# A change to a kernel

A Trainium2 kernel in raw Bass. Each change is traced through the code before it is run; then its result is given, and at the end why.

## The inputs

From the reference program:

~~~python
D_MODEL = 1024
BATCH = 1
SEQ = 512
DEPTH = 2
CHUNK = 64
Q_BLOCK = 128
EPS = 1e-6
NEG_INF = -1e30
MLA_HEADS = 8
QK_NOPE = 64
QK_ROPE = 32
V_HEAD = 64
Q_LORA = 256
KV_LORA = 128
ROPE_THETA = 10000.0
MLA_WIDTH = MLA_HEADS * V_HEAD
POOL_WINDOWS = (2, 4, 8, 16)
POOL_GROUPS = 4
POOL_GROUP_DIM = 64
POOL_WIDTH = POOL_GROUPS * POOL_GROUP_DIM
POOL_MAX_WIN = 16
SGU_BLOCK = 128
SGU_GROUPS = 4
SGU_GROUP_DIM = 64
SGU_WIDTH = SGU_GROUPS * SGU_GROUP_DIM
CONV_K = 3
CONV_WIDTH = 256
N_BRANCH = 4
D_FF = ((8 * D_MODEL + 3 * 256 - 1) // (3 * 256)) * 256
IN_SIZES = (Q_LORA, KV_LORA, QK_ROPE, POOL_WIDTH, SGU_WIDTH, SGU_WIDTH,
            CONV_WIDTH, CONV_WIDTH, CONV_WIDTH, N_BRANCH * D_MODEL)
IN_WIDTH = sum(IN_SIZES)
N_A = DEPTH // 2
N_B = DEPTH - N_A
LEFT_CHUNKS = 8
BAND = (LEFT_CHUNKS + 1) * CHUNK
PAD = LEFT_CHUNKS * CHUNK
D_RNN = D_MODEL
LRU_BLOCKS = 8
LRU_BW = D_RNN // LRU_BLOCKS
CONV_W = 4
LRU_C = 8.0
N_HEADS = 16
HEAD_DIM = D_MODEL // N_HEADS
def setup_inputs(seed=0):
    out = dict(first_inputs(seed))
    for name, value in second_inputs(seed + 1).items():
        if name != "x":
            out[name + "_2"] = value
    return out
def setup_inputs(seed=0):
    import zlib
    import numpy as np
    out = dict(_drawn_inputs(seed))
    spreads = {}
    factors = {'g_cq': 6.738,
     'g_ckv': 4.102,
     'a_norm_2': 4.298,
     'a_conv_b_2': 3.94,
     'a_b_gate_2': 8.0,
     'kv_norm_2': 8.0,
     'k_norm_2': 8.0,
     'b_norm_2': 8.0,
     'b_q_norm_2': 8.0,
     'b_rel_bias_2': 8.0}
    for name, (base, spread) in spreads.items():
        noise = np.random.default_rng([zlib.crc32(name.encode()), seed]).standard_normal(out[name].shape)
        drawn = base * np.exp(spread * noise) if base else spread * noise
        out[name] = __import__('jax').numpy.asarray(drawn.astype(out[name].dtype))
    for name, factor in factors.items():
        out[name] = (out[name] * factor).astype(out[name].dtype)
    return out
~~~

## The kernel

This version passes the check below. Parts that the changes do not touch are left out, as marked.

~~~python
import concourse.bass as bass
from concourse import mybir
from contextlib import ExitStack
F32 = mybir.dt.float32
F32R = mybir.dt.float32r
ALU = mybir.AluOpType
ACT = mybir.ActivationFunctionType
AX = mybir.AxisListType
P = 128
S = 512
D = 1024
DT = D // P
# ... lines 13 to 18 left out
UNIT = 8 * P
WSLOTS = 4
# ... lines 21 to 26 left out
U_IN, U_SLOTS, U_YA, U_OUT = 18, 6 * H1 - 1, DT // 2, DT
U_FFN = 2 * FT + DT * len(CHUNKS)
U_LAYER = U_IN + U_SLOTS + U_YA + U_OUT + U_FFN
# ... lines 30 to 36 left out
U_K, U_V, U_Q, U_O = DT, 8, DT, DT
U_SECOND = U_AIN + U_AGATE + U_AOUT + U_MLP + U_K + U_V + U_Q + U_O + U_MLP
NU = L1 * U_LAYER + U_SECOND
B2 = L1 * U_LAYER
# ... lines 41 to 50 left out
NORMS = {}
# ... lines 52 to 56 left out
    NORMS[_n] = (len(NORMS), _base, _pbase, _t, _pe)
# ... lines 58 to 61 left out
SPLIT, SRC, _at, _src = {}, {}, 0, 0
# ... lines 63 to 67 left out
    SPLIT[_n], SRC[_n] = _at, _src
    _at += _t
    _src += _t * _v
XDONE = {"post_mix0": 0, "post_ffn0": 8, "post_mix1": 16, "post_ffn1": 24, "a_out": 32, "mlp0": 40, "b_out": 48, "mlp1": 56}
def build(nc, xT, w_all, vecs, cossin, win_fix, pool_w, sgu_wT, sgu_b, sgu_g, bias2, outT):
# ... lines 73 to 81 left out
    KB = 1024
    X = at("X", [P, DT, S], F32, room(16 * KB))
    w_hi = at("w_hi", [P, WSLOTS, UNIT], F32R, room(WSLOTS * 4 * KB))
    ow = room(WSLOTS * 4 * KB)
    w_raw = at("w_raw", [P, WSLOTS, UNIT], F32, ow)
    w_lo = at("w_lo", [P, WSLOTS, UNIT], F32R, ow)
# ... lines 88 to 134 left out
    ACC = at("ACC", [P, S], F32, og)
    SQ = at("SQ", [P, 2, S], F32, og + 2 * KB)
# ... lines 137 to 141 left out
    ones = at("ones", [P, P], F32, room(512))
# ... lines 143 to 154 left out
    with ctx:
        ps = ctx.enter_context(nc.psum_tensor("ps", [P, 8, S], F32))
        def sem(n):
            return ctx.enter_context(nc.semaphore(n))
        w_loaded = [sem(f"w_loaded{i}") for i in range(WSLOTS)]
        w_hi_ready, w_lo_ready, w_used, unit_out = sem("w_hi_ready"), sem("w_lo_ready"), sem("w_used"), sem("unit_out")
        w_lo_half = sem("w_lo_half")
        consts_loaded, consts_made = sem("consts_loaded"), sem("consts_made")
        x_loaded = [sem(f"x_loaded{k}") for k in range(DT)]
# ... lines 164 to 170 stand in the diff
        src_ready = sem("src_ready")
        hi_ready = sem("hi_ready")
        lo_ready = sem("lo_ready")
        chain = sem("chain")
        a_chain = sem("a_chain")
        part_mm, out_free = sem("part_mm"), sem("out_free")
        br_mm, br_act, br_vec = sem("br_mm"), sem("br_act"), sem("br_vec")
        s_ready, max_ready, exp_done, s_free = sem("s_ready"), sem("max_ready"), sem("exp_done"), sem("s_free")
        p_ready, t_done, pt_a, pt_v, pv_done = sem("p_ready"), sem("t_done"), sem("pt_a"), sem("pt_v"), sem("pv_done")
        sig_done = sem("sig_done")
        merged, merged_hi, merged_lo = sem("merged"), sem("merged_hi"), sem("merged_lo")
        f_lin, f_act = sem("f_lin"), sem("f_act")
        lru_act, lru_vec = sem("lru_act"), sem("lru_vec")
        lru_mm, lru_sig, lru_tanh, lru_exp = sem("lru_mm"), sem("lru_sig"), sem("lru_tanh"), sem("lru_exp")
        rec_tap, lru_sq = sem("rec_tap"), sem("lru_sq")
        lru_sum, lru_root, gelu_done = sem("lru_sum"), sem("lru_root"), sem("gelu_done")
        eps_ready = sem("eps_ready")
        post_inv, post_turned = sem("post_inv"), sem("post_turned")
        hn_sq, hn_mm, hn_mean, hn_root, hn_inv, hn_row, hn_turned, hn_done = (
            sem("hn_sq"), sem("hn_mm"), sem("hn_mean"), sem("hn_root"), sem("hn_inv"), sem("hn_row"), sem("hn_turned"), sem("hn_done"))
        inv_ready, scaled_done = sem("inv_ready"), sem("scaled_done")
        bias_loaded = sem("bias_loaded")
        stored = sem("stored")
# ... lines 194 to 222 left out
        def first_units(l):
            u = l * U_LAYER
            return dict(win=u, slots=u + U_IN, ya=u + U_IN + U_SLOTS, out=u + U_IN + U_SLOTS + U_YA,
                        ffn=u + U_IN + U_SLOTS + U_YA + U_OUT)
# ... lines 227 to 235 left out
            return Kn if h % 2 else Kh
        YA0 = N_OUT1 - DT
        def turned1(h):
            return probs if h % 2 else probsT
        def bank(o):
            return 4 + (o + 3) % 4
# ... lines 242 to 247 stand in the diff
        UM0 = UAO + U_AOUT
        UK = UM0 + U_MLP
        UVV = UK + U_K
        UQ = UVV + U_V
        UO = UQ + U_Q
        UM1 = UO + U_O
        block = ctx.enter_context(nc.Block())
        @block.sync
        def _(eng):
            eng.dma_start(V[:], vecs).then_inc(consts_loaded, 16)
            eng.dma_start(w_raw[:, 0, :], w_all[0]).then_inc(w_loaded[0], 16)
            for k in range(DT):
                eng.dma_start(X[:, k, :], xT[k * P:(k + 1) * P, :]).then_inc(x_loaded[k], 16)
            for s in range(1, WSLOTS):
                eng.dma_start(w_raw[:, s, :], w_all[s]).then_inc(w_loaded[s], 16)
            eng.dma_start(CS[:], cossin).then_inc(tables_loaded, 16)
            eng.dma_start(winfix[:], win_fix).then_inc(tables_loaded, 16)
            with eng.Fori(1, NU // WSLOTS) as i:
                for s in range(WSLOTS):
                    eng.wait_ge(w_used, i * WSLOTS + (s - WSLOTS + 1))
                    eng.dma_start(w_raw[:, s, :], w_all[bass.ds(i * WSLOTS + s, 1)].rearrange("o p n -> (o p) n")).then_inc(w_loaded[s], 16)
            for k in range(DT):
                eng.wait_ge(x_done, XDONE["mlp1"] + k + 1)
                eng.dma_start(outT[k * P:(k + 1) * P, :], X[:, k, :]).then_inc(stored, 16)
            eng.wait_ge(stored, 16 * DT)
        @block.gpsimd
        def _(eng):
            made = [0]
            def make(ins):
                made[0] += 1
                ins.then_inc(consts_made, 1)
                eng.wait_ge(consts_made, made[0])
# ... lines 280 to 285 left out
            make(eng.memset(ones64[64:128, 64:128], 1.0))
            for rows, value, lo in ((Qh[96:128, :], 1.0, 0), (Kh[96:128, :], NEG, 64)):
                make(eng.memset(rows, value))
                make(eng.affine_select(out=rows, in_=rows, compare_op=ALU.is_ge, fill=0.0, base=-lo,
                                       pattern=[[1, S]], channel_multiplier=-P))
                make(eng.affine_select(out=rows, in_=rows, compare_op=ALU.is_ge, fill=0.0, base=lo + 63,
                                       pattern=[[-1, S]], channel_multiplier=P))
            def low(u, s):
                eng.wait_ge(w_hi_ready, u + 1)
                nc.gpsimd.tensor_tensor(w_lo[:, s, 0:UNIT // 2], w_raw[:, s, 0:UNIT // 2], f(w_hi[:, s, 0:UNIT // 2]),
# ... lines 296 to 304 stand in the diff
                eng.wait_ge(hi_ready, SPLIT["att2"] + h + 1)
                nc.gpsimd.tensor_tensor(of_tiles(Y_lo, h // 2, h), scaled2(h), f(of_tiles(Y_hi, h // 2, h)), ALU.subtract).then_inc(lo_ready, 1)
                if h in (4, 7):
                    low(UO + 2 + (h > 4), 2 + (h > 4))
            with eng.Fori(UO // WSLOTS + 1, NU // WSLOTS) as i:
                for s in range(WSLOTS):
                    low(i * WSLOTS + s, s)
        @block.scalar
        def _(act):
            def split_weights(u, c):
                if isinstance(u, int) and u >= NU:
                    return
                act.wait_ge(w_loaded[c % WSLOTS], (u - (c % WSLOTS)) * (16 // WSLOTS) + 16)
                nc.scalar.activation(w_hi[:, c % WSLOTS, :], w_raw[:, c % WSLOTS, :], ACT.Copy).then_inc(w_hi_ready, 1)
            def tick(u, c=None):
                split_weights(u + AHEAD, (u if c is None else c) + AHEAD)
            def norm_tile(name, src, ready, k, split, dst):
                n, b, pb, t, on_pe = NORMS[name]
                if ready is x_loaded:
                    act.wait_ge(x_loaded[k], 16)
                else:
                    act.wait_ge(ready[0], ready[1] + k + 1)
# ... lines 327 to 333 stand in the diff
                    act.wait_ge(sq_added, b + k - 1)
                nc.scalar.activation(SQ[:, (b + k) % 2, :], src(k), ACT.Square).then_inc(sq_ready, 1)
                if split:
                    nc.scalar.activation(dst(k), src(k), ACT.Copy, scale=v(name, k)).then_inc(hi_ready, 1)
            def norm(name, src, ready, d, split=None, dst=None, meanwhile=None, by_token=False, after=None):
                n, b, pb, t, on_pe = NORMS[name]
                for k in range(t):
                    norm_tile(name, src, ready, k, split, dst)
                    if after:
                        after(k)
                norm_root(name, d, meanwhile, by_token)
            def norm_root(name, d, meanwhile=None, by_token=False):
                n, b, pb, t, on_pe = NORMS[name]
                if meanwhile:
                    meanwhile()
                act.wait_ge(ssum_ready, n + 1)
                if not on_pe:
                    act.wait_ge(sq_added, b + t)
                if by_token:
                    nc.scalar.activation(st[:, 1, 8:12], ps[:, 7, 0:4], ACT.Sqrt, bias=v("eps"), scale=1.0 / d).then_inc(std_ready, 1)
                    return
                nc.scalar.activation(SQ[:, 0 if on_pe else (b + t) % 2, :], ps[:, 7, :], ACT.Sqrt, bias=v("eps"), scale=1.0 / d).then_inc(std_ready, 1)
# ... lines 356 to 362 left out
            H_dst = lambda k: H_hi[:, k, :]
# ... lines 364 to 444 left out
            for l in range(L1):
                U = first_units(l)
                w0 = U["win"]
                def layer_tables():
                    for dst, src in ((poolw, pool_w), (sguw, sgu_wT), (sgub, sgu_b), (sgug, sgu_g)):
                        act.dma_start(dst[:], src[l]).then_inc(layer_loaded, 16)
                if l:
# ... lines 452 to 459 stand in the diff
                        act.wait_ge(x_loaded[k], 16)
                        nc.scalar.activation(H_hi[:, k, :], X[:, k, :], ACT.Copy, scale=v("pre_mix0", k)).then_inc(hi_ready, 1)
                    split_weights(1, 1)
                    norm("pre_mix0", lambda k: X[:, k, :], x_loaded, D, meanwhile=lambda: (tick(w0 + 1), tick(w0 + 2), layer_tables()),
                         after=lambda k: tick(U["win"]) if k == 3 else None)
                for u in range(w0 + 2 if l else w0 + 3, w0 + 4):
                    tick(u)
                norm(f"cq{l}", lambda k: A[:, k, :], (unit_out, w0), 256, True, lambda k: C_hi[:, k, :], lambda: tick(w0 + 4))
# ... lines 468 to 503 left out
                def post_square(name, u0, k):
                    norm_tile(name, lambda k: Dn[:, k, :], (unit_out, u0), k, None, None)
                def post_root(name):
                    nc.scalar.activation(hn[:, 0, 0:1], ones[:, 0:1], ACT.Sqrt)
                    norm_root(name, D, by_token=True)
                for k in range(1, U_OUT):
                    tick(U["out"] + k)
                    post_square(f"post_mix{l}", U["out"], k - 1)
# ... lines 512 to 518 stand in the diff
                    for j in range(size):
                        e = off + j + l * FT
                        for q in range(2):
                            if 2 * j + q >= ticked:
                                tick(u0 + 2 * j + q if i is None else i * 24 + (u0 + 2 * j + q), u0 + 2 * j + q)
                        e = e if i is None else i * 8 + e
                        act.wait_ge(f_lin, e + 1)
                        nc.scalar.activation(fb[:, j % 2, :], fa[:, j % 2, :], ACT.Silu).then_inc(f_act, 1)
                        act.wait_ge(src_ready, e + (1 + SRC[f"ffn{l}"] - l * FT))
                        nc.scalar.activation(Y_hi[:, j, :], XS[:, j % 2, :], ACT.Copy).then_inc(hi_ready, 1)
                    for m in range(DT):
                        tick(u0 + 2 * size + m if i is None else i * 24 + (u0 + 2 * size + m), u0 + 2 * size + m)
                        if last and m:
                            post_square(f"post_ffn{l}", U["ffn"] + U_FFN - DT, m - 1)
                ffn(8, 0, U["ffn"], 0, 4)
                ffn(8, 0, U["ffn"], 1)
                if l == 0:
                    act.wait_ge(lru_vec, 1)
                    nc.scalar.activation(sp[:, 8:16], sp[:, 0:8], ACT.Exp).then_inc(lru_act, 1)
                    act.wait_ge(lru_act, 1)
                    nc.scalar.activation(sp[:, 16:24], sp[:, 8:16], ACT.Ln, bias=1.0).then_inc(lru_act, 1)
                ffn(6, 16, U["ffn"] + 48, None, 0, True)
# ... lines 541 to 547 stand in the diff
            def gates(q):
                if q % 2:
                    act.wait_ge(w_used, U_GATE[q // 2] + 1)
                else:
                    act.wait_ge(lru_mm, q // 2 + 1)
                for n in (2 * q, 2 * q + 1):
# ... lines 554 to 557 left out
            def tap(k):
                act.wait_ge(unit_out, U_REC[k] + 1)
# ... lines 560 to 579 left out
            def lru_hi(k):
                act.wait_ge(src_ready, SRC["lru"] + k + 1)
# ... lines 582 to 640 left out
            def mlp(n, U0):
# ... lines 642 to 644 left out
                def quarter(i, first, last):
                    for j in range(8):
# ... lines 647 to 649 left out
                        act.wait_ge(w_used, u + 1)
# ... lines 651 to 667 left out
            def head_raw(i, u, b, dst, scale):
                act.wait_ge(w_used, u + 1)
# ... lines 670 to 681 left out
            act.wait_ge(sq_added, NORMS["mlp1"][1])
# ... lines 683 to 691 left out
            for u in range(UVV + 1, UVV + 8):
                tick(u)
                if u >= UVV + 5:
                    for k in range(2 * (u - UVV - 5), 2 * (u - UVV - 5) + 2):
                        act.wait_ge(w_used, u)
                        nc.scalar.activation(H_hi[:, k, :], X[:, k, :], ACT.Copy, scale=v("b_norm", k)).then_inc(hi_ready, 1)
            act.wait_ge(w_used, UVV + 8)
            for k in (6, 7):
                nc.scalar.activation(H_hi[:, k, :], X[:, k, :], ACT.Copy, scale=v("b_norm", k)).then_inc(hi_ready, 1)
# ... lines 701 to 718 left out
        def _(pe):
            MM = nc.tensor.matmul
            def three(out, wh, wl, xh, xl, start, stop):
                MM(out, wh, xh, start=start, stop=False)
                MM(out, wh, xl, start=False, stop=False)
                return MM(out, wl, xh, start=False, stop=stop)
            def unit(u, c, out, xh, xl, tiles, free, ready=None, squares=None, step=1, made=lo_ready):
                pe.wait_ge(w_lo_ready, u + 1)
                if free is not None:
                    pe.wait_ge(unit_out, free)
                s = c % WSLOTS
                for k in range(tiles):
                    if squares:
                        squares(k)
                    if ready is not None:
# ... lines 734 to 765 stand in the diff
            Mh, Ml = (lambda k: M_hi[:, k, :]), (lambda k: M_lo[:, k, :])
# ... lines 767 to 787 stand in the diff
            def keep_awake(n):
                for _ in range(n):
# ... lines 790 to 800 stand in the diff
                for j in range(4):
                    m = MM(ps[:, 6, j * P:(j + 1) * P], st[:, 0, 8 + j:9 + j].to_broadcast([P, P]), ident[:], start=True, stop=True)
                m.then_inc(post_turned, 1)
                keep_awake(6)
            def turn(probs_of, at, done):
                col = [0, 0, 0, 256]
# ... lines 807 to 856 left out
            def o_tile(k):
                s = UO % WSLOTS
                if k == 0:
                    pe.wait_ge(w_lo_ready, UO + 1)
                    pe.wait_ge(s_free, H2)
                pe.wait_ge(lo_ready, SPLIT["att2"] + 2 * (k + 1))
# ... lines 863 to 884 left out
            def project(l, u, o, keys):
                pe.wait_ge(w_lo_ready, u + 1)
                s = u % WSLOTS
                for out, c, tiles in ((o, 0, (0, 1)), (o + 1, 2 * P, (2,)))[:1 + keys]:
# ... lines 889 to 893 left out
                    m.then_inc(w_used if c or not keys else part_mm, 1)
            def slot(l, h):
# ... lines 896 to 901 left out
                else:
                    pe.wait_ge(unit_out, first_units(l)["slots"] - 1)
# ... lines 904 to 914 left out
                pe.wait_ge(w_lo_ready, u + 1)
                if h == 0:
                    pe.wait_ge(lo_ready, SPLIT[f"conv{l}"] + 2)
                for y in range(3):
# ... lines 919 to 923 left out
                    m.then_inc(w_used if y == 2 else part_mm, 1)
                if h < H1 - 1:
                    project(l, U["qk"], O["q"], h % 2)
                if h % 2:
                    pe.wait_ge(pt_a, g + 1)
                    pe.wait_ge(pt_v, g + 1)
                    if h > 1:
                        pe.wait_ge(lo_ready, SPLIT[f"att{l}"] + h // 2)
                    values(h - 1)
                gate(0)
            def attended(l):
                for q in range(U_YA):
                    u = first_units(l)["ya"] + q
                    pe.wait_ge(w_lo_ready, u + 1)
                    for e in range(2):
                        o = YA0 + 2 * q + e
                        freed(l, o)
                        for k in range(4):
                            if q == 0 and e == 0:
                                pe.wait_ge(lo_ready, SPLIT[f"att{l}"] + k + 1)
                            c0 = (4 * e + k) * P
                            m = three(ps[:, bank(o), :], w_hi[:, u % 4, c0:c0 + P], w_lo[:, u % 4, c0:c0 + P], Y_hi[:, k, :], Y_lo[:, k, :], k == 0, k == 3)
                        m.then_inc(w_used if e else part_mm, 1)
            pe.wait_ge(consts_made, 6)
            for _ in range(20):
                MM(ps[:, 5, 0:P], ones64[:], ident[:], start=True, stop=True)
            pe.wait_ge(consts_made, 12)
            for l in range(L1):
# ... lines 952 to 959 stand in the diff
                    norm("pre_mix0")
                    gemm(w0 + 3, 2, Hh, Hl)
                norm(f"cq{l}")
                gemm(w0 + 5, 2, Hh, Hl)
                norm(f"ckv{l}")
                gemm(w0 + 7, 3, Hh, Hl)
                pe.wait_ge(unit_out, w0 + 8)
# ... lines 967 to 974 left out
                pe.wait_ge(std_ready, NORMS[f"ckv{l}"][0] + 1)
# ... lines 976 to 987 left out
                pe.wait_ge(lo_ready, SPLIT[f"pool{l}"] + 2)
# ... lines 989 to 991 left out
                pe.wait_ge(w_lo_ready, u + 1)
                pe.wait_ge(out_free, N_OUT1 * l + 2)
                for i in range(4):
                    t = slice(i * P, (i + 1) * P)
                    o = ps[:, bank(2 + i), :]
                    MM(o, C_hi[:, 2, t], w_hi[:, u % 4, 0:S], start=True, stop=False)
                    MM(o, C_hi[:, 2, t], w_lo[:, u % 4, 0:S], start=False, stop=False)
                    m = MM(o, C_lo[:, 2, t], w_hi[:, u % 4, 0:S], start=False, stop=True)
                m.then_inc(w_used, 1)
                for h in range(H1):
                    slot(l, h)
                attended(l)
                uo = U["out"]
# ... lines 1005 to 1011 stand in the diff
                        unit(u, u0 + j, ps[:, (u0 + j) % 4, :], Hh, Hl, 8, u - 3)
                    for m in range(8):
# ... lines 1014 to 1024 stand in the diff
                if n < 4:
                    pe.wait_ge(unit_out, U_REC[4 + (n - B2) % 4] + 1)
                else:
                    pe.wait_ge(gelu_in, n - 3)
                unit(U_GELU[n], U_GELU[n], ps[:, n % 4, :], Hh, Hl, 8, None)
            def gates(q):
                u = U_GATE[q // 2]
                pe.wait_ge(w_lo_ready, u + 1)
                if q:
                    pe.wait_ge(lru_sig, q)
                else:
                    pe.wait_ge(std_ready, NORMS["a_norm"][0] + 1)
                    pe.wait_ge(src_ready, SRC["rec"] + 4)
                for n in (2 * q, 2 * q + 1):
                    pe.wait_ge(lo_ready, SPLIT["rec"] + n + 1)
                    for e in range(2):
# ... lines 1041 to 1047 stand in the diff
            gates(1)
            rec_unit(7)
            gelu_unit(0)
            gates(2)
            gelu_unit(1)
# ... lines 1053 to 1059 stand in the diff
                    for j in range(8):
                        unit(i * 16 + (U0 + j), U0 + j, ps[:, (U0 + j) % 4, :], Hh, Hl, 8, i * 16 + (U0 + j - 3),
                             SPLIT[f"mlp_in{n}"] if first and j == 0 else None)
                        if first and j == 0:
                            norm(f"mlp{n}")
                    for m in range(8):
                        c = U0 + 8 + m
                        unit(i * 16 + c, c, ps[:, c % 4, :], Yh, Yl, 8, i * 16 + (c - 3), None if m else i * 8 + SPLIT[f"mlp{n}"])
# ... lines 1068 to 1087 left out
            def between(i, at=4):
                def one(k):
                    if k == at:
                        if i % 8 >= 2:
                            head_turn(i - 2)
                        if i % 8:
                            head_sums(i - 1)
                return one
            unit(UK, UK, ps[:, UK % 4, :], Hh, Hl, 8, UK - 3, SPLIT["kv_norm"])
            n, b, pb, t, on_pe = NORMS["kv_norm"]
            pe.wait_ge(sq_added, b + t)
            pe.wait_ge(std_ready, n)
            for j in range(4):
                m = MM(ps[:, 7, j:j + 1], ACC[:, j * P:(j + 1) * P], ones[:, 0:1], start=True, stop=True)
            m.then_inc(ssum_ready, 1)
# ... lines 1103 to 1106 left out
            for half in range(2):
                for q in range(4):
                    u = UVV + 4 * half + q
                    pe.wait_ge(w_lo_ready, u + 1)
# ... lines 1111 to 1115 left out
                    for k in range(2):
# ... lines 1117 to 1123 left out
                        for i in range(4):
                            t = slice(i * P, (i + 1) * P)
                            first, last = q == 0 and k == 0, q == 3 and k == 1
# ... lines 1127 to 1130 left out
                    m.then_inc(w_used, 1)
            for t in range(8):
                if t == 0:
                    pe.wait_ge(unit_out, UVV + 4)
                elif t == 1:
                    pe.wait_ge(unit_out, UVV + 8)
# ... lines 1137 to 1148 left out
            o_tile(7).then_inc(w_used, 1)
# ... lines 1150 to 1152 left out
        def _(dve):
# ... lines 1154 to 1170 left out
            def out_of(u):
                dve.sem_inc(unit_out, 1)
            def add_squares(name, k):
                n, b, pb, t, on_pe = NORMS[name]
                dve.wait_ge(sq_ready, b + k + 1)
                if k == 0:
                    i = VE.tensor_copy(ACC[:], SQ[:, (b + k) % 2, :])
                else:
                    i = VE.tensor_tensor(ACC[:], ACC[:], SQ[:, (b + k) % 2, :], ALU.add)
                i.then_inc(sq_added, 1)
                dve.wait_ge(sq_added, b + k + 1)
            def root(name, dst):
                n, b, pb, t, on_pe = NORMS[name]
                dve.wait_ge(std_ready, n + 1)
                return VE.reciprocal(dst, SQ[:, 0 if on_pe else (b + t) % 2, :])
            def lo_gain(split, k, src, gain, hi, lo):
                dve.wait_ge(hi_ready, SPLIT[split] + k + 1)
                VE.scalar_tensor_tensor(lo, src, gain, f(hi), ALU.mult, ALU.subtract).then_inc(lo_ready, 1)
                dve.wait_ge(lo_ready, SPLIT[split] + k + 1)
# ... lines 1190 to 1309 left out
            def slot(l, h):
# ... lines 1311 to 1329 left out
                for y in range(3):
                    dve.wait_ge(sig_done, l * 4 * DT + 4 * h + y + 1)
                    if y == 2:
                        dve.wait_ge(w_used, U["bcd"] + 1)
# ... lines 1334 to 1344 left out
            def attended(l):
                def low(m):
                    dve.wait_ge(merged_hi, l * DT + m + 1)
                    VE.tensor_tensor(M_lo[:, m, :], XS[:, m % 2, :], f(M_hi[:, m, :]), ALU.subtract).then_inc(merged_lo, 1)
                    dve.wait_ge(merged_lo, l * DT + m + 1)
                for m in range(DT):
                    u = first_units(l)["ya"] + m // 2
                    dve.wait_ge(sig_done, l * 4 * DT + 4 * m + 4)
                    if m % 2:
                        dve.wait_ge(w_used, u + 1)
# ... lines 1355 to 1358 left out
                    VE.tensor_tensor(XS[:, m % 2, :], G[:, 0, :], Mp[:, m, :], ALU.add).then_inc(merged, 1)
# ... lines 1360 to 1363 left out
            def lo_of(split, k, dst, src, hi):
                dve.wait_ge(hi_ready, SPLIT[split] + k + 1)
                VE.tensor_tensor(dst, src, f(hi), ALU.subtract).then_inc(lo_ready, 1)
                dve.wait_ge(lo_ready, SPLIT[split] + k + 1)
            dve.wait_ge(consts_loaded, 16)
            for l in range(L1):
                U = first_units(l)
                w0 = U["win"]
# ... lines 1372 to 1410 left out
                dve.sem_inc(br_vec, 1)
# ... lines 1412 to 1426 left out
                for t in range(2):
                    dve.wait_ge(hi_ready, SPLIT[f"pool{l}"] + t + 1)
# ... lines 1429 to 1434 left out
                    i.then_inc(lo_ready, 1)
                    dve.wait_ge(lo_ready, SPLIT[f"pool{l}"] + t + 1)
# ... lines 1437 to 1449 left out
                dve.wait_ge(w_used, w0 + UV1 + 1)
# ... lines 1451 to 1453 left out
                for h in range(H1):
                    slot(l, h)
                attended(l)
                for k in range(U_OUT - 1):
                    copy_out(U["out"] + k, Dn[:, k, :])
# ... lines 1459 to 1465 stand in the diff
                    st_ = 24
                    at_ = (lambda c: c) if i is None else (lambda c: i * st_ + c)
                    e_ = (lambda c: c) if i is None else (lambda c: i * 8 + c)
                    for j in range(size):
                        dve.wait_ge(w_used, at_(u0 + 2 * j + 1))
                        VE.tensor_tensor(fa[:, j % 2, :], ps[:, (u0 + 2 * j) % 4, :], RS[:], ALU.mult).then_inc(f_lin, 1)
                        dve.wait_ge(f_lin, e_(l * FT + off + j + 1))
                        dve.sem_inc(unit_out, 1)
                        dve.wait_ge(w_used, at_(u0 + 2 * j + 2))
                        dve.wait_ge(f_act, e_(l * FT + off + j + 1))
                        lk(VE.tensor_tensor(XS[:, j % 2, :], fb[:, j % 2, :], ps[:, (u0 + 2 * j + 1) % 4, :], ALU.mult))
                        dve.sem_inc(unit_out, 1)
                        VE.tensor_tensor(XS[:, j % 2, :], XS[:, j % 2, :], RS[:], ALU.mult).then_inc(src_ready, 1)
                        k0 = SPLIT[f"ffn{l}"] + off + j + 1
                        dve.wait_ge(src_ready, e_(SRC[f"ffn{l}"] + off + j + 1))
                        dve.wait_ge(hi_ready, e_(k0))
                        VE.tensor_tensor(Y_lo[:, j, :], XS[:, j % 2, :], f(Y_hi[:, j, :]), ALU.subtract).then_inc(lo_ready, 1)
                        dve.wait_ge(lo_ready, e_(k0))
                    for m in range(8):
                        c = u0 + 2 * size + m
                        dve.wait_ge(w_used, at_(c + 1))
                        if i == 0:
                            VE.tensor_copy(Dn[:, m, :], ps[:, c % 4, :]).then_inc(unit_out, 1)
                        else:
                            VE.tensor_tensor(Dn[:, m, :], Dn[:, m, :], ps[:, c % 4, :], ALU.add).then_inc(unit_out, 1)
                        dve.wait_ge(unit_out, at_(c + 1))
# ... lines 1492 to 1498 stand in the diff
                    VE.tensor_scalar(sp[:, 32:40], sp[:, 24:32], 0.0, None, ALU.max).then_inc(lru_vec, 1)
                    dve.wait_ge(lru_vec, 1)
                for i in range(2):
                    ffn(8, U["ffn"], i, 0, link)
                if l == 0:
                    dve.wait_ge(lru_act, 2)
                    link(VE.tensor_tensor(sp[:, 24:32], sp[:, 16:24], sp[:, 32:40], ALU.add))
# ... lines 1506 to 1510 left out
            def rec_out(k):
                dve.wait_ge(w_used, U_REC[k] + 1)
                VE.tensor_tensor(recp[:, k, 3:515], ps[:, (B2 + k) % 4, :], RS[:], ALU.mult).then_inc(unit_out, 1)
                dve.wait_ge(unit_out, U_REC[k] + 1)
                if k == 6:
                    dve.sem_inc(unit_out, 1)
            def conv(k):
# ... lines 1518 to 1520 left out
                VE.scalar_tensor_tensor(rec[:, k, :], recp[:, k, 0:S], v("a_conv", k), tapped(k), ALU.mult, ALU.add).then_inc(src_ready, 1)
# ... lines 1522 to 1524 left out
            def gelu_out(n):
                dve.wait_ge(w_used, U_GELU[n] + 1)
                VE.tensor_tensor(gelu_g[:, n, :], ps[:, n % 4, :], RS[:], ALU.mult).then_inc(gelu_in, 1)
                dve.wait_ge(gelu_in, n + 1)
                dve.sem_inc(unit_out, 1)
                if n == 1:
                    dve.sem_inc(unit_out, 1)
# ... lines 1532 to 1535 left out
            def spread(n):
                dve.wait_ge(lru_sq, n + 1)
                VE.scalar_tensor_tensor(lru_t[:, n, :], spare(n) if n >= 4 else lru_u[:, n, :], 1.0, lru_t[:, n, :], ALU.add, ALU.mult).then_inc(lru_sum, 1)
# ... lines 1539 to 1544 left out
            def product(n):
                dve.wait_ge(gelu_done, n + 1)
                VE.tensor_tensor(spare(n), lru_t[:, n, :], gelu_g[:, n, :], ALU.mult).then_inc(src_ready, 1)
                dve.wait_ge(src_ready, SRC["lru"] + n + 1)
                if n:
                    lru_lo(n - 1)
# ... lines 1551 to 1604 left out
            def add_to_x(u, k, name):
                dve.wait_ge(w_used, u + 1)
                VE.tensor_tensor(X[:, k, :], X[:, k, :], ps[:, u % 4, :], ALU.add).then_inc(x_done, 1)
                dve.wait_ge(x_done, XDONE[name] + k + 1)
                dve.sem_inc(unit_out, 1)
# ... lines 1610 to 1613 left out
            def mlp(n, U0):
                link(root(f"mlp{n}", RS[:]))
                def ups(i, lk):
                    for j in range(8):
                        dve.wait_ge(f_act, i * 8 + (L1 * FT + n * 32 + j + 1))
                        dve.sem_inc(unit_out, 1)
# ... lines 1620 to 1624 left out
                        VE.tensor_tensor(Y_lo[:, j, :], XS[:, j % 2, :], f(Y_hi[:, j, :]), ALU.subtract).then_inc(lo_ready, 1)
                        dve.wait_ge(lo_ready, i * 8 + k0)
                def body(i, lk):
                    ups(i, lk)
                    for m in range(8):
                        c = U0 + 8 + m
                        dve.wait_ge(w_used, i * 16 + (c + 1))
# ... lines 1632 to 1718 left out
def lay_out(inp):
# ... lines 1720 to 1728 left out
        at = 0
# ... lines 1730 to 1818 left out
    for half in range(2):
        for t in range(2):
            win = (2, 4, 8, 16)[2 * t + half]
# ... lines 1822 to 1841 left out
~~~

## The check

Each version is built for the chip and then run in the instruction-level simulator with its race detector on. The run must end, and the outputs must be finite and agree with the reference within bounds. A version can fail by a data race, a semaphore race, a deadlock, NaN or inf, wrong values, a read of memory that it has not written, or a refusal by the build. The simulator fills memory that was never written with NaN and refuses most reads of bytes that still belong to an earlier tile.

## Change 1, to the kernel above

~~~diff
--- before.py
+++ after.py
@@ -164,7 +164,7 @@
         tables_loaded = sem("tables_loaded")
         layer_loaded = sem("layer_loaded")
         x_done = sem("x_done")
-        sqp_ready, sq_summed = sem("sqp_ready"), sem("sq_summed")
+        sqp_ready, sq_pooled = sem("sqp_ready"), sem("sq_pooled")
         g_lin = sem("g_lin")
         gelu_in, cq_root = sem("gelu_in"), sem("cq_root")
         sq_ready, sq_added, ssum_ready, std_ready = sem("sq_ready"), sem("sq_added"), sem("ssum_ready"), sem("std_ready")
@@ -242,6 +242,8 @@
         def part(l, h, n):
             return N_PART * l + 1 + S_PARTS[h] + n + 1
         UAO = B2 + DT + U_AGATE + DT
+        DOUBLE = (("pre_ffn0", first_units(0)["ffn"]), ("pre_mix1", first_units(1)["win"]),
+                  ("pre_ffn1", first_units(1)["ffn"]), ("a_norm", B2))
         U_REC = tuple(B2 + i for i in (0, 1, 2, 3, 4, 5, 6, 8))
         U_GATE = (B2 + 7, B2 + 11)
         U_GELU = tuple(B2 + i for i in (9, 10, 12, 13, 14, 15, 16, 17))
@@ -296,9 +298,32 @@
                                         ALU.subtract).then_inc(w_lo_half, 1)
                 nc.gpsimd.tensor_tensor(w_lo[:, s, UNIT // 2:UNIT], w_raw[:, s, UNIT // 2:UNIT], f(w_hi[:, s, UNIT // 2:UNIT]),
                                         ALU.subtract).then_inc(w_lo_ready, 1)
-            with eng.Fori(0, UO // WSLOTS) as i:
-                for s in range(WSLOTS):
-                    low(i * WSLOTS + s, s)
+            def lows(a, b):
+                first, last = -(-a // WSLOTS), b // WSLOTS
+                for u in range(a, first * WSLOTS):
+                    low(u, u % WSLOTS)
+                with eng.Fori(first, last) as i:
+                    for s in range(WSLOTS):
+                        low(i * WSLOTS + s, s)
+                for u in range(last * WSLOTS, b):
+                    low(u, u % WSLOTS)
+            def pooled(name):
+                n, b, pb, t, on_pe = NORMS[name]
+                eng.wait_ge(std_ready, n)
+                for k in range(t):
+                    eng.wait_ge(sqp_ready, pb + k + 1)
+                    if k == 0:
+                        i = nc.gpsimd.tensor_copy(ACC[:], SQ[:, k % 2, :])
+                    else:
+                        eng.wait_ge(sq_pooled, pb + k)
+                        i = nc.gpsimd.tensor_tensor(ACC[:], ACC[:], SQ[:, k % 2, :], ALU.add)
+                    i.then_inc(sq_pooled, 1)
+            at = 0
+            for name, u0 in DOUBLE:
+                lows(at, u0 + 4)
+                pooled(name)
+                at = u0 + 4
+            lows(at, UO)
             low(UO, 0)
             low(UO + 1, 1)
             for h in range(H2):
@@ -327,7 +352,7 @@
                 if on_pe:
                     nc.scalar.activation(dst(k), src(k), ACT.Copy, scale=v(name, k)).then_inc(hi_ready, 1)
                     if k >= 2:
-                        act.wait_ge(sq_summed, pb // 8 * 7 + k - 1)
+                        act.wait_ge(sq_pooled, pb + k - 1)
                     nc.scalar.activation(SQ[:, k % 2, :], src(k), ACT.Square).then_inc(sqp_ready, 1)
                     return
                 if b + k >= 2:
@@ -452,8 +477,8 @@
                     act.wait_ge(w_used, U["win"])
                     act.wait_ge(lo_ready, SPLIT[f"conv{l - 1}"] + 2)
                     layer_tables()
-                    norm(f"pre_mix{l}", lambda k: X[:, k, :], (x_done, XDONE[f"post_ffn{l - 1}"]), D, True, H_dst,
-                         after=lambda k: tick(U["win"] + 1) if k == 3 else None)
+                    tick(U["win"] + 1)
+                    norm(f"pre_mix{l}", lambda k: X[:, k, :], (x_done, XDONE[f"post_ffn{l - 1}"]), D, True, H_dst)
                 else:
                     split_weights(0, 0)
                     for k in range(DT):
@@ -512,7 +537,8 @@
                 norm_tile(f"post_mix{l}", lambda k: ps[:, (U["out"] + k) % 4, :], (w_used, U["out"]), DT - 1, None, None)
                 post_root(f"post_mix{l}")
                 tick(U["ffn"])
-                norm(f"pre_ffn{l}", lambda k: X[:, k, :], (x_done, XDONE[f"post_mix{l}"]), D, True, H_dst, after=lambda k: tick(U["ffn"] + 1) if k == 3 else None)
+                tick(U["ffn"] + 1)
+                norm(f"pre_ffn{l}", lambda k: X[:, k, :], (x_done, XDONE[f"post_mix{l}"]), D, True, H_dst)
                 tick(U["ffn"] + 2)
                 tick(U["ffn"] + 3)
                 def ffn(size, off, u0, i, ticked=0, last=False):
@@ -541,7 +567,8 @@
                 post_square(f"post_ffn{l}", U["ffn"] + U_FFN - DT, DT - 1)
                 post_root(f"post_ffn{l}")
                 tick((l + 1) * U_LAYER)
-            norm("a_norm", lambda k: X[:, k, :], (x_done, XDONE["post_ffn1"]), D, True, H_dst, after=lambda k: tick(B2 + 1) if k == 3 else None)
+            tick(B2 + 1)
+            norm("a_norm", lambda k: X[:, k, :], (x_done, XDONE["post_ffn1"]), D, True, H_dst)
             def rec_hi(k):
                 act.wait_ge(src_ready, SRC["rec"] + k + 1)
                 nc.scalar.activation(Y_hi[:, k, :], rec[:, k, :], ACT.Copy).then_inc(hi_ready, 1)
@@ -734,32 +761,45 @@
                         pe.wait_ge(made, ready + (step * (k + 1)))
                     m = three(out, w_hi[:, s, k * P:(k + 1) * P], w_lo[:, s, k * P:(k + 1) * P], xh(k), xl(k), k == 0, k == tiles - 1)
                 m.then_inc(w_used, 1)
-            def together(u0, n, xh, xl, ready, squares, wide=5, late=0):
-                pe.wait_ge(w_lo_ready, u0 + n - (1 if late else 0))
-                pe.wait_ge(unit_out, u0 + n - 4 - (1 if late else 0))
-                def product(u, k):
-                    s = u % WSLOTS
-                    return three(ps[:, s, :], w_hi[:, s, k * P:(k + 1) * P], w_lo[:, s, k * P:(k + 1) * P], xh(k), xl(k), k == 0, k == DT - 1)
-                def tile(k):
+            def product(u, k, xh, xl):
+                s = u % WSLOTS
+                return three(ps[:, s, :], w_hi[:, s, k * P:(k + 1) * P], w_lo[:, s, k * P:(k + 1) * P], xh(k), xl(k), k == 0, k == DT - 1)
+            def together(u0, n, xh, xl, ready, wide=5, summed=None):
+                for k in range(wide):
                     pe.wait_ge(lo_ready, ready + k + 1)
-                for k in range(wide):
-                    tile(k)
-                    for u in range(u0, u0 + n - (1 if k < late else 0)):
-                        if late and k == late and u == u0 + n - 1:
-                            pe.wait_ge(w_lo_ready, u0 + n)
-                            pe.wait_ge(unit_out, u0 + n - 4)
-                            for q in range(late):
-                                product(u, q)
-                        product(u, k)
-                    if squares:
-                        squares(k)
+                    for u in range(u0, u0 + n):
+                        if k == 0:
+                            pe.wait_ge(w_lo_ready, u + 1)
+                            pe.wait_ge(unit_out, u - 3)
+                        product(u, k, xh, xl)
                 for u in range(u0, u0 + n):
                     for k in range(wide, DT):
                         if u == u0:
-                            tile(k)
-                        m = product(u, k)
-                        if u == u0 and squares:
-                            squares(k)
+                            pe.wait_ge(lo_ready, ready + k + 1)
+                        m = product(u, k, xh, xl)
+                    m.then_inc(w_used, 1)
+                    if summed and u == u0 + 1:
+                        norm(summed)
+            def join_late(u0, n, xh, xl, ready, wide=5, late=1):
+                last = u0 + n - 1
+                pe.wait_ge(w_lo_ready, last)
+                pe.wait_ge(unit_out, last - 4)
+                for k in range(wide):
+                    pe.wait_ge(lo_ready, ready + k + 1)
+                    for u in range(u0, last):
+                        product(u, k, xh, xl)
+                    if k == late:
+                        pe.wait_ge(w_lo_ready, last + 1)
+                        pe.wait_ge(unit_out, last - 3)
+                        for q in range(late):
+                            product(last, q, xh, xl)
+                    if k >= late:
+                        product(last, k, xh, xl)
+                for u in range(u0, u0 + n):
+                    for k in range(wide, DT):
+                        if u == u0:
+                            pe.wait_ge(lo_ready, ready + k + 1)
+                        m = product(u, k, xh, xl)
                     m.then_inc(w_used, 1)
             Hh, Hl = (lambda k: H_hi[:, k, :]), (lambda k: H_lo[:, k, :])
             Yh, Yl = (lambda k: Y_hi[:, k, :]), (lambda k: Y_lo[:, k, :])
@@ -767,21 +807,12 @@
             def gemm(u0, n, xh, xl, tiles=8):
                 for u in range(u0, u0 + n):
                     unit(u, u, ps[:, u % 4, :], xh, xl, tiles, u - 3 if u >= 4 else None)
-            def square_sum(name):
-                n, b, pb, t, on_pe = NORMS[name]
-                def one(k):
-                    if k == 0:
-                        pe.wait_ge(std_ready, n)
-                    pe.wait_ge(sqp_ready, pb + k + 1)
-                    MM(ps[:, 7, :], ones[:], SQ[:, k % 2, :], start=k == 0, stop=k == t - 1).then_inc(sq_summed if k < t - 1 else ssum_ready, 1)
-                return one
             def norm(name):
                 n, b, pb, t, on_pe = NORMS[name]
                 if on_pe:
-                    for k in range(t):
-                        square_sum(name)(k)
-                    return
-                pe.wait_ge(sq_added, b + t)
+                    pe.wait_ge(sq_pooled, pb + t)
+                else:
+                    pe.wait_ge(sq_added, b + t)
                 if n:
                     pe.wait_ge(std_ready, n)
                 MM(ps[:, 7, :], ones[:], ACC[:], start=True, stop=True).then_inc(ssum_ready, 1)
@@ -790,11 +821,13 @@
                     MM(ps[:, 5, 0:2 * P], ones[:], CS[:, 0:2 * P], start=True, stop=True)
             def post_norm(p, name):
                 n, b, pb, t, on_pe = NORMS[name]
-                keep_awake(2 if name.startswith("post_mix") else 5)
-                pe.wait_ge(sq_added, b + t)
+                pe.wait_ge(sq_added, b + t - 1)
                 pe.wait_ge(std_ready, n)
                 for j in range(4):
-                    m = MM(ps[:, 7, j:j + 1], ACC[:, j * P:(j + 1) * P], ones[:, 0:1], start=True, stop=True)
+                    MM(ps[:, 7, j:j + 1], ACC[:, j * P:(j + 1) * P], ones[:, 0:1], start=j == 0, stop=False)
+                pe.wait_ge(sq_ready, b + t)
+                for j in range(4):
+                    m = MM(ps[:, 7, j:j + 1], SQ[:, (b + t - 1) % 2, j * P:(j + 1) * P], ones[:, 0:1], start=False, stop=j == 3)
                 m.then_inc(ssum_ready, 1)
                 keep_awake(2)
                 pe.wait_ge(post_inv, p + 1)
@@ -952,8 +985,8 @@
                 U = first_units(l)
                 w0 = U["win"]
                 if l:
-                    together(w0, 3, Hh, Hl, SPLIT[f"pre_mix{l}"], square_sum(f"pre_mix{l}"))
-                    gemm(w0 + 3, 2, Hh, Hl)
+                    together(w0, 4, Hh, Hl, SPLIT[f"pre_mix{l}"], summed=f"pre_mix{l}")
+                    gemm(w0 + 4, 1, Hh, Hl)
                 else:
                     unit(w0, w0, ps[:, w0 % 4, :], Hh, Hl, 8, None, SPLIT[f"pre_mix{l}"])
                     gemm(w0 + 1, 2, Hh, Hl)
@@ -1005,7 +1038,7 @@
                 unit(uo, uo, ps[:, uo % 4, :], Mh, Ml, 8, uo - 3, DT * l, made=merged_lo)
                 gemm(uo + 1, U_OUT - 1, Mh, Ml)
                 post_norm(2 * l, f"post_mix{l}")
-                together(U["ffn"], 3, Hh, Hl, SPLIT[f"pre_ffn{l}"], square_sum(f"pre_ffn{l}"))
+                together(U["ffn"], 4, Hh, Hl, SPLIT[f"pre_ffn{l}"], summed=f"pre_ffn{l}")
                 def ffn(size, u0, i, e, first=0):
                     for j in range(first, 2 * size):
                         u = u0 + j if i is None else i * 24 + (u0 + j)
@@ -1014,11 +1047,11 @@
                         c = u0 + 2 * size + m
                         u = c if i is None else i * 24 + c
                         unit(u, c, ps[:, c % 4, :], Yh, Yl, size, u - 3, (e if i is None else i * 8 + e) if m == 0 else None)
-                ffn(8, U["ffn"], 0, SPLIT[f"ffn{l}"], 3)
+                ffn(8, U["ffn"], 0, SPLIT[f"ffn{l}"], 4)
                 ffn(8, U["ffn"], 1, SPLIT[f"ffn{l}"])
                 ffn(6, U["ffn"] + 48, None, SPLIT[f"ffn{l}"] + 16)
                 post_norm(2 * l + 1, f"post_ffn{l}")
-            together(B2, 3, Hh, Hl, SPLIT["a_norm"], square_sum("a_norm"))
+            together(B2, 4, Hh, Hl, SPLIT["a_norm"], summed="a_norm")
             def rec_unit(k):
                 unit(U_REC[k], U_REC[k], ps[:, (B2 + k) % 4, :], Hh, Hl, 8, B2 + k - 3)
             def gelu_unit(n):
@@ -1041,7 +1074,7 @@
                         c0 = (2 * (n % 4) + e) * P
                         m = three(ps[:, 4 + 2 * (n % 2) + e, :], w_hi[:, u % 4, c0:c0 + P], w_lo[:, u % 4, c0:c0 + P], Y_hi[:, n, :], Y_lo[:, n, :], True, True)
                 m.then_inc(w_used if q % 2 else lru_mm, 1)
-            for k in (3, 4, 5):
+            for k in (4, 5):
                 rec_unit(k)
             gates(0)
             rec_unit(6)
@@ -1053,7 +1086,7 @@
             gates(3)
             for n in range(2, DT):
                 gelu_unit(n)
-            together(UAO, 3, Yh, Yl, SPLIT["lru"], None, late=1)
+            join_late(UAO, 3, Yh, Yl, SPLIT["lru"])
             gemm(UAO + 3, DT - 3, Yh, Yl)
             def mlp(n, U0):
                 def quarter(i, first):
@@ -1459,7 +1492,7 @@
                     if k:
                         add_squares(f"post_mix{l}", k - 1)
                 add_squares(f"post_mix{l}", DT - 2)
-                add_squares(f"post_mix{l}", DT - 1)
+                dve.sem_inc(sq_added, 1)
                 copy_out(U["out"] + DT - 1, Dn[:, DT - 1, :])
                 post_norm(2 * l, f"post_mix{l}", f"pre_ffn{l}", f"pre_ffn{l}")
                 def ffn(size, u0, i, off, lk, last=False):
@@ -1492,7 +1525,7 @@
                         if last and m:
                             add_squares(f"post_ffn{l}", m - 1)
                     if last:
-                        add_squares(f"post_ffn{l}", DT - 1)
+                        dve.sem_inc(sq_added, 1)
                 if l == 0:
                     link(VE.tensor_scalar(sp[:, 24:32], v("a_lam", 0, 8), -1.0, None, ALU.mult))
                     link(VE.tensor_tensor(sp[:, 0:8], sp[:, 24:32], v("a_lam", 0, 8), ALU.min))
~~~

### Trace

1. Hunks in order.
- `sq_summed` becomes `sq_pooled`.
- `DOUBLE` names four norms with their first unit.
- GpSimd: one Fori becomes `lows` segments with `pooled(name)` between, touching ACC, SQ, `sqp_ready`, `sq_pooled`.
- ScalarE: the k >= 2 wait becomes `sq_pooled >= pb + k - 1`, and `tick(u0+1)` moves ahead of three norms.
- PE: `together` takes n=4 with `summed`, `join_late` splits off, `square_sum` goes, `norm` reads ACC for `on_pe`.
- PE `post_norm`: the last square is read from SQ into bank 7 by accumulation.
- PE callers: `gemm(w0 + 4, 1)`, `ffn(..., 4)`, rec units 4 and 5.
- VectorE: the last `add_squares` of post_mix and post_ffn becomes `dve.sem_inc(sq_added, 1)`.

2. GpSimd segments. With a segment [a,b), `first` is ceil(a/4) and `last` is floor(b/4). For a=6, b=21 the prologue is 6,7, the loop covers 8 to 19, and the tail is 20. Each unit is made once and in order, with slot u%4. `low(UO,0)` fits UO%4 = 0. Closed by the ranges.

3. Can GpSimd stall in `lows(at, u0+4)` before a norm? It needs `w_hi_ready >= u0+4`, so unit u0+3 must be split. AHEAD is left out, but layer 0 fixes it: `split_weights(0,0)` and `(1,1)`, then `tick(w0)` must split unit 2, so AHEAD = 2. `tick(u0+1)` therefore splits u0+3. Its load waits for `w_used >= u0`, which the preceding units give. For pre_ffn, pre_mix1 and a_norm the tick now precedes the norm, so no cycle forms. After the norm, splitting u0+4 needs `w_used >= u0+1`, which PE reaches before `norm(summed)`. Closed.

4. `pooled` by hand, k=0,1,2,7. k=0 waits `std_ready >= n` and `sqp_ready >= pb+1`, then copies SQ slot 0 to ACC. k=1 also waits `sq_pooled >= pb+1` and adds slot 1. ScalarE at k=2 waits `sq_pooled >= pb+1` before rewriting slot 0, which has been read. At k=7 it waits pb+6, so k=5's read of slot 1 is done. PE waits pb+8, reads ACC and raises `ssum_ready`. ScalarE writes its Sqrt into SQ[:,0] only after that. The old expression `pb // 8 * 7` shows eight tiles per such norm, and DOUBLE is in program order.

5. Who else writes ACC? VectorE's `add_squares` at k=0 waits on a Square issued after the previous `norm_root`, which waited for PE's read. At the other end, `std_ready >= n` follows the previous norm's `ssum_ready`, so GpSimd's copy is behind PE's last read of ACC. ACC and SQ are SBUF tensors and the ops are plain copy and add, legal on GpSimd; neither is PSUM. What else lies at `og` is in left-out lines.

6. `together` with n=4. Units u0 to u0+3 use banks 0 to 3, one each. At k=0 each waits `unit_out >= u-3`; the last needs u0, given by the copy of unit u0-1. Tiles 5 to 7 finish each unit, and `norm` writes bank 7 after u0+1. Bank 7's last reader is covered by `std_ready >= n`. Callers continue at w0+4, ffn index 4 and rec 4, so no unit is repeated or skipped. `join_late` waits `last` and `last - 4`, then `last + 1` and `last - 3`, the same numbers as the old `late=1`. Closed.

7. Accumulation in `post_norm`. Does start only at j=0 lose columns? The Trainium skill's page on PSUM says the first flag clears the written-bits of the whole bank in the written quadrants, and later unflagged writes overwrite where bits are clear. Columns 1 to 3 overwrite, then the four SQ products add. SQ slot (b+t-1)%2 is read after `sq_ready >= b+t`. The next rewrite of SQ is behind `ssum_ready`. Values stay correct.

8. Counting `sq_added`. `add_squares` at index 6 waits for b+7, then the `sem_inc` gives b+8. ScalarE's `norm_root` wait `b + t` is met, and later norms still start from b+8. One engine increments, each time behind its own wait, so no semaphore race appears.

9. What left with the removed `add_squares(..., DT - 1)`? It held `dve.wait_ge(sq_ready, b + k + 1)`, that is b+8: ScalarE's eighth Square complete. For post_ffn that Square reads Dn, and SBUF reads are harmless. For post_mix ScalarE has
`norm_tile(..., lambda k: ps[:, (U["out"] + k) % 4, :], (w_used, U["out"]), DT - 1, None, None)`,
which reads the PSUM bank of unit U["out"]+7 once `w_used >= U["out"]+8`.

10. VectorE's next line is `copy_out(U["out"] + DT - 1, Dn[:, DT - 1, :])`, the evacuation of that same unit. Its body is left out; its arguments make it a read of bank (U["out"]+7)%4. Before the change it came after the b+8 wait, hence after the Square. Now VectorE has only waited for `sq_ready >= b+7`, the seventh Square. The eighth Square also waits `sq_added >= b+6`, already passed. Does any other wait order the pair? In the printed lines `sem_inc` orders nothing from ScalarE, and ScalarE waits on no `unit_out` here.

11. The result is two whole-bank reads by two engines, over all four quadrants. ScalarE starts the eighth Square right after the seventh if the unit is finished; VectorE adds the seventh and then copies, so the windows can overlap. The Trainium skill's PSUM page counts ScalarE-read against VectorE-read on one bank and quadrant as a collision, with wrong data for the readers. PE's later write to the bank is safe, since `post_norm` waits `sq_ready >= b+t` and `together` waits `unit_out`.

12. Weighing. Weight pacing, ACC ownership, bank 7 accumulation and counts close on printed waits. One ordering is gone: the ScalarE Square and the VectorE copy of the last post_mix bank, in both layers. Doubt remains over whether the detector counts two reads and over `copy_out`'s hidden body. The forecast is a PSUM bank conflict, reported as a data race, first at post_mix0.

Verdict before the run: it fails with a data race (chance of passing: 42 in 100).

### Result

The version failed with a data race.

~~~text
PsumBankConflict: PSUM bank conflict (core 0): Activation READ(ps) and the earlier DVE READ(ps) both use PSUM bank 0, partitions 0-31, and nothing orders them: the earlier instruction is DVE instruction #326 and engine Activation is only synchronized with DVE instructions through #324.
Prior Instruction I-16166 : DVE TensorCopy wait:S[w_used]>=77 out=[dt.float32@Dn_84_set+3584:[[4096, 128], [1, 512]]] in=[dt.float32@ps_set:[[4096, 128], [1, 512]]]  update:S[unit_out]++1
Current Instruction I-1022 : ACT Activation wait:S[sq_added]>=17 out=[dt.float32@SQ_95_set:[[1024, 128], [1, 512]]] in=[dt.float32@ps_set:[[4096, 128], [1, 512]], 0, 1, 0] func=ActivationFunctionType.Square  update:S[sq_ready]++1
~~~

## Trying a fix

Steps 9 to 11 found it: ACT's wait `sq_added` >= 17 is b + 6 with b = 11, the eighth post_mix0 Square; DVE's `w_used` >= 77 belongs to `copy_out` of unit 76, bank 0. VectorE must wait for `sq_ready` b + 8 before that copy.

~~~diff
--- before.py
+++ after.py
@@ -1494,4 +1494,5 @@
                 add_squares(f"post_mix{l}", DT - 2)
                 dve.sem_inc(sq_added, 1)
+                dve.wait_ge(sq_ready, NORMS[f"post_mix{l}"][1] + DT)
                 copy_out(U["out"] + DT - 1, Dn[:, DT - 1, :])
                 post_norm(2 * l, f"post_mix{l}", f"pre_ffn{l}", f"pre_ffn{l}")
~~~

The copy now follows the eighth Square's completion in both layers, so the two bank reads are ordered. That Square needs only `w_used` and `sq_added` >= b + 6, both already on their way, so no cycle forms, and no count changes. For post_ffn the Square reads `Dn`, outside PSUM. A later fault in the GpSimd sums or in the accumulation in bank 7 could still have been hidden; the printed waits speak against it. Chance of passing: 77 in 100.

The patched version passed the check.

The run confirms that one added wait clears the conflict and that the rest of change 1 passes with it, though not on a chip, where the patched version was not run. It cures the fault. It puts back, before the last post_mix copy, the wait for the eighth Square that the removed call held. The last square still skips the sum in `ACC`.

## Why change 1 failed

The rule is the message's: two engines may not use one PSUM bank on the same partitions with nothing to order them, reads included. The Trainium skill's page on PSUM gives it for the chip: a ScalarE read and a VectorE read overlapping on one bank and quadrant collided with wrong data, so an overlap would do harm there. Before the change, the wait inside the eighth `add_squares` call protected these lines.

The trace in hindsight. The forecast was right. Steps 9 and 10 decided it: they name the wait lost with the removed call and the two readers of the last bank, and step 11 supplies the rule. Step 10 rested on the left-out body of `copy_out`; the message confirms a TensorCopy from `ps`. The result settles step 12's doubt whether two reads count: the message prints READ against READ. Step 5 left open what else lies at `og`; the patched version's pass shows no fault there. Layer 1's pair is likely the same but is not in the message; the patch covers it, since the line stands in the loop over layers. The patched version keeps the rest of the change, including the post_ffn `sem_inc`, whose Square reads `Dn` in SBUF, as step 9 says.

To carry over. When a call is removed or replaced by a bare semaphore increment, list the waits inside the call and check whether a later PSUM access on that engine, a read included, relied on one to stay apart from another engine's access to the same bank and quadrant.
